# A change to a kernel

A Trainium2 kernel in Tile. Each change is traced through the code before it is run; then its result is given, and at the end why.

## The reference

~~~python
import math
import jax, jax.numpy as jnp
from jax import lax
import numpy as np
D_MODEL = 1024
BATCH = 1
SEQ = 512
DEPTH = 1
N_HEADS = 8
HEAD_DIM = 64
V_DIM = 2 * HEAD_DIM
QK_WIDTH = N_HEADS * 2 * HEAD_DIM
ATTN_WIDTH = N_HEADS * V_DIM
LRU_WIDTH = D_MODEL
LRU_BLOCKS = 8
LRU_BLOCK = LRU_WIDTH // LRU_BLOCKS
CONV_WIDTH = 4
LRU_C = 8.0
D_FF = 4 * D_MODEL
N_BUCKETS = 32
MAX_DISTANCE = 128
Q_BLOCK = 128
EPS = 1e-6
IN_WIDTH = 3 * QK_WIDTH // 2 * 0 + QK_WIDTH + QK_WIDTH + ATTN_WIDTH + 2 * LRU_WIDTH + 2 * D_MODEL
kernel_name = 'hybrid_diffattn_rglru_gated_block'
def rmsnorm(x, g):
    x32 = x.astype(jnp.float32)
    y = x32 * lax.rsqrt(jnp.mean(jnp.square(x32), axis=-1, keepdims=True) + EPS)
    return (y * g.astype(jnp.float32)).astype(x.dtype)
def rel_bucket(n):
    max_exact = N_BUCKETS // 2
    n = jnp.maximum(n, 0)
    nf = jnp.maximum(n, 1).astype(jnp.float32)
    large = max_exact + (jnp.log(nf / max_exact) / math.log(MAX_DISTANCE / max_exact)
                         * (N_BUCKETS - max_exact)).astype(jnp.int32)
    large = jnp.minimum(large, N_BUCKETS - 1)
    return jnp.where(n < max_exact, n, large)
def diff_attention(q, k, v, q_g, k_g, rel_bias, lam, subln_g, lambda_init):
    B, S = q.shape[0], q.shape[1]
    q = rmsnorm(q, q_g)
    k = rmsnorm(k, k_g)
    nb = S // Q_BLOCK
    qb = jnp.transpose(q.reshape(B, nb, Q_BLOCK, N_HEADS, 2, HEAD_DIM), (1, 0, 2, 3, 4, 5))
    k_pos = jnp.arange(S, dtype=jnp.int32)
    scale = HEAD_DIM ** -0.5
    bias_tab = rel_bias.astype(jnp.float32)
    def one_block(args):
        q_blk, blk = args
        q_pos = blk * Q_BLOCK + jnp.arange(Q_BLOCK, dtype=jnp.int32)
        rel = q_pos[:, None] - k_pos[None, :]
        bias = jnp.transpose(bias_tab[rel_bucket(rel)], (2, 0, 1))
        logits = jnp.einsum('bqhcd,bkhcd->bhcqk', q_blk, k).astype(jnp.float32) * scale
        logits = logits + bias[None, :, None]
        logits = jnp.where(rel >= 0, logits, -jnp.inf)
        p = jax.nn.softmax(logits, axis=-1)
        attn = p[:, :, 0] - lam * p[:, :, 1]
        return jnp.einsum('bhqk,bkhe->bqhe', attn.astype(v.dtype), v)
    out = lax.map(one_block, (qb, jnp.arange(nb, dtype=jnp.int32)))
    out = jnp.transpose(out, (1, 0, 2, 3, 4)).reshape(B, S, N_HEADS, V_DIM)
    out = rmsnorm(out, subln_g) * (1.0 - lambda_init)
    return out.reshape(B, S, ATTN_WIDTH)
def rg_lru_branch(xr, gr, conv_w, conv_b, w_a, b_a, w_x, b_x, lru_lambda):
    B, S, W = xr.shape
    gate = jax.nn.gelu(gr)
    xpad = jnp.pad(xr, ((0, 0), (CONV_WIDTH - 1, 0), (0, 0)))
    xc = conv_b
    for tap in range(CONV_WIDTH):
        xc = xc + xpad[:, tap:tap + S] * conv_w[tap]
    xblk = xc.reshape(B, S, LRU_BLOCKS, LRU_BLOCK)
    r = jax.nn.sigmoid(jnp.einsum('bsne,nef->bsnf', xblk, w_a) + b_a).reshape(B, S, W)
    i = jax.nn.sigmoid(jnp.einsum('bsne,nef->bsnf', xblk, w_x) + b_x).reshape(B, S, W)
    log_a = -LRU_C * r.astype(jnp.float32) * jax.nn.softplus(-lru_lambda.astype(jnp.float32))
    a = jnp.exp(log_a)
    mult = jnp.sqrt(-jnp.expm1(2.0 * log_a))
    b = mult * (i * xc).astype(jnp.float32)
    def combine(c1, c2):
        a1, b1 = c1
        a2, b2 = c2
        return a1 * a2, a2 * b1 + b2
    _, h = lax.associative_scan(combine, (a, b), axis=1)
    return (h.astype(xr.dtype)) * gate
def setup_inputs(seed: int = 0) -> dict:
    key = jax.random.key(seed)
    ks = jax.random.split(key, 24)
    f32 = jnp.float32
    nrm = lambda k, shape, scale: jax.random.normal(k, shape, f32) * scale
    gain = lambda k, shape: 1.0 + 0.05 * jax.random.normal(k, shape, f32)
    x = jax.random.normal(ks[0], (BATCH, SEQ, D_MODEL), f32)
    u = jax.random.uniform(ks[15], (DEPTH, LRU_WIDTH), f32, minval=0.9, maxval=0.999)
    a0 = u ** (1.0 / LRU_C)
    lru_lambda = jnp.log(a0) - jnp.log1p(-a0)
    return {
        'x': x,
        'norm_mix_g': gain(ks[1], (DEPTH, D_MODEL)),
        'w_in': nrm(ks[2], (DEPTH, D_MODEL, IN_WIDTH), D_MODEL ** -0.5),
        'q_norm_g': gain(ks[3], (DEPTH, HEAD_DIM)),
        'k_norm_g': gain(ks[4], (DEPTH, HEAD_DIM)),
        'lambda_q1': nrm(ks[5], (DEPTH, HEAD_DIM), 0.1),
        'lambda_k1': nrm(ks[6], (DEPTH, HEAD_DIM), 0.1),
        'lambda_q2': nrm(ks[7], (DEPTH, HEAD_DIM), 0.1),
        'lambda_k2': nrm(ks[8], (DEPTH, HEAD_DIM), 0.1),
        'subln_g': gain(ks[9], (DEPTH, V_DIM)),
        'conv_w': nrm(ks[10], (DEPTH, CONV_WIDTH, LRU_WIDTH), CONV_WIDTH ** -0.5),
        'conv_b': nrm(ks[11], (DEPTH, LRU_WIDTH), 0.02),
        'w_rg_a': nrm(ks[12], (DEPTH, LRU_BLOCKS, LRU_BLOCK, LRU_BLOCK), LRU_BLOCK ** -0.5),
        'b_rg_a': nrm(ks[13], (DEPTH, LRU_BLOCKS, LRU_BLOCK), 0.02),
        'w_rg_x': nrm(ks[14], (DEPTH, LRU_BLOCKS, LRU_BLOCK, LRU_BLOCK), LRU_BLOCK ** -0.5),
        'b_rg_x': nrm(ks[16], (DEPTH, LRU_BLOCKS, LRU_BLOCK), 0.02),
        'lru_lambda': lru_lambda,
        'w_proj_attn': nrm(ks[17], (DEPTH, ATTN_WIDTH, D_MODEL), ATTN_WIDTH ** -0.5),
        'w_proj_rnn': nrm(ks[18], (DEPTH, LRU_WIDTH, D_MODEL), LRU_WIDTH ** -0.5),
        'w_out': nrm(ks[19], (DEPTH, D_MODEL, D_MODEL), D_MODEL ** -0.5),
        'norm_mlp_g': gain(ks[20], (DEPTH, D_MODEL)),
        'w_up': nrm(ks[21], (DEPTH, D_MODEL, D_FF), D_MODEL ** -0.5),
        'w_down': nrm(ks[22], (DEPTH, D_FF, D_MODEL), D_FF ** -0.5),
        'rel_bias': nrm(ks[23], (N_BUCKETS, N_HEADS), 0.5),
    }
def reference(x, norm_mix_g, w_in, q_norm_g, k_norm_g, lambda_q1, lambda_k1, lambda_q2, lambda_k2,
              subln_g, conv_w, conv_b, w_rg_a, b_rg_a, w_rg_x, b_rg_x, lru_lambda,
              w_proj_attn, w_proj_rnn, w_out, norm_mlp_g, w_up, w_down, rel_bias):
    B, S, _ = x.shape
    offs = np.cumsum([QK_WIDTH, QK_WIDTH, ATTN_WIDTH, LRU_WIDTH, LRU_WIDTH, D_MODEL]).tolist()
    for l in range(DEPTH):
        lambda_init = 0.8 - 0.6 * math.exp(-0.3 * l)
        h = rmsnorm(x, norm_mix_g[l])
        proj = jnp.einsum('bsd,de->bse', h, w_in[l])
        q, k, v, xr, gr, g_attn, g_rnn = jnp.split(proj, offs, axis=-1)
        q = q.reshape(B, S, N_HEADS, 2, HEAD_DIM)
        k = k.reshape(B, S, N_HEADS, 2, HEAD_DIM)
        v = v.reshape(B, S, N_HEADS, V_DIM)
        lam = (jnp.exp(jnp.sum(lambda_q1[l].astype(jnp.float32) * lambda_k1[l].astype(jnp.float32)))
               - jnp.exp(jnp.sum(lambda_q2[l].astype(jnp.float32) * lambda_k2[l].astype(jnp.float32)))
               + lambda_init)
        attn_out = diff_attention(q, k, v, q_norm_g[l], k_norm_g[l], rel_bias, lam, subln_g[l], lambda_init)
        rnn_out = rg_lru_branch(xr, gr, conv_w[l], conv_b[l], w_rg_a[l], b_rg_a[l],
                                w_rg_x[l], b_rg_x[l], lru_lambda[l])
        y_attn = jnp.einsum('bse,ed->bsd', attn_out, w_proj_attn[l])
        y_rnn = jnp.einsum('bse,ed->bsd', rnn_out, w_proj_rnn[l])
        merged = jax.nn.sigmoid(g_attn) * y_attn + jax.nn.sigmoid(g_rnn) * y_rnn
        x = x + jnp.einsum('bsd,de->bse', merged, w_out[l])
        h2 = rmsnorm(x, norm_mlp_g[l])
        up = jnp.square(jax.nn.relu(jnp.einsum('bsd,df->bsf', h2, w_up[l])))
        x = x + jnp.einsum('bsf,fd->bsd', up, w_down[l])
    return x
_drawn_inputs = setup_inputs
def setup_inputs(seed=0):
    import zlib
    import numpy as np
    out = dict(_drawn_inputs(seed))
    spreads = {}
    factors = {'k_norm_g': 2.701, 'lambda_q1': 64.0, 'lambda_k2': 3.396, 'b_rg_a': 64.0, 'b_rg_x': 39.255}
    for name, (base, spread) in spreads.items():
        noise = np.random.default_rng([zlib.crc32(name.encode()), seed]).standard_normal(out[name].shape)
        drawn = base * np.exp(spread * noise) if base else spread * noise
        out[name] = __import__('jax').numpy.asarray(drawn.astype(out[name].dtype))
    for name, factor in factors.items():
        out[name] = (out[name] * factor).astype(out[name].dtype)
    return out
~~~

## The kernel

This version passes the check below. Parts that the changes do not touch are left out, as marked.

~~~python
import math
from contextlib import ExitStack
import numpy as np
import concourse.bass as bass
import concourse.tile as tile
from concourse import mybir
from concourse.masks import make_identity
from concourse._compat import with_exitstack
F32 = mybir.dt.float32
F32R = mybir.dt.float32r
I32 = mybir.dt.int32
AF = mybir.ActivationFunctionType
ALU = mybir.AluOpType
AX = mybir.AxisListType
ORDER = mybir.DependencyInfo(mybir.DependencyClass.NoSync, mybir.DependencyReason.DATA)
P = 128
S = 512
DM = 1024
NT = S // P
KT = DM // P
NH = 8
DFF = 4096
EPS = 1e-6
LAMBDA_INIT = 0.8 - 0.6 * math.exp(0.0)
NBUCKET = 32
TW = 640
MASKED = -1e30
C_CW, C_CB, C_BA, C_BX, C_LM, C_QG, C_KG, C_SG, C_G1, C_G2 = 0, 32, 40, 48, 56, 64, 65, 66, 67, 75
NSM = 83
@with_exitstack
def tile_block(ctx: ExitStack, tc: tile.TileContext, x, w_in, w_rga, w_rgx, w_pa, w_pr, w_o,
               w_up, w_dn, rel_bias, smalls, lamv, onehot, out):
    nc = tc.nc
    cp = ctx.enter_context(tc.tile_pool(name="cp", bufs=1))
    dp = ctx.enter_context(tc.tile_pool(name="dp", bufs=1, space=bass.MemoryType.DRAM))
    wp = ctx.enter_context(tc.tile_pool(name="wp", bufs=3))
    hp = ctx.enter_context(tc.tile_pool(name="hp", bufs=1))
    sm = ctx.enter_context(tc.tile_pool(name="sm", bufs=4))
    sm.tile([P, 16], F32, name="apart", bufs=1)
    es_ps = ExitStack()
    def psum_pool(name):
        es_ps.close()
        return es_ps.enter_context(tc.tile_pool(name=name, bufs=1, space=bass.MemoryType.PSUM, reuse_waits="tile"))
    pp = psum_pool("ppa")
    nb = {"acc": 3, "at": 5}
    last = {}
    class InOrder:
        def __init__(self, engine):
            self.engine = engine
        def __getattr__(self, op):
            f = getattr(self.engine, op)
            def go(*a, **k):
                ins = f(*a, **k)
                i = ins.ins if hasattr(ins, "ins") else ins
                if self.engine in last:
                    tc.add_manual_dep(i, last[self.engine], ORDER, reason="order")
                last[self.engine] = i.name
                return ins
            return go
    V, A, G, T = InOrder(nc.vector), InOrder(nc.scalar), InOrder(nc.gpsimd), nc.tensor
    def psum(tag):
        return pp.tile([P, 512], F32, tag=tag, name=tag, bufs=nb[tag])
    slots = [4]
    def weight_pair(shift, own=None):
        ts = [(own or wp).tile([P, 1024 + 64], F32R, tag=t, name=t, bufs=1 if own else 4) for t in ("whi", "wlo")]
        return [t[:, shift // 4:shift // 4 + 1024].rearrange("p (k c) -> p k c", k=4) for t in ts]
    class Weights:
        def __init__(self, ahead, raws):
            self.reqs, self.raw, self.units, self.shift = [], [], [], []
            self.pos, self.done, self.ahead, self.raws = 0, 0, ahead, raws
        def cols(self, w, c0, shift=0, k0=0, n=KT):
            for k0 in range(k0, k0 + n, 4):
                self.reqs.append((w[k0 // 4, c0 // 256], 4))
                self.shift.append(shift)
            return self
        def fetch(self):
            while len(self.raw) < min(len(self.reqs), len(self.units) + self.raws):
                src, a = self.reqs[len(self.raw)]
                raw = wp.tile([P, a, 1024 // a], F32, tag="wraw", name="wraw", bufs=2)
                nc.sync.dma_start(raw, src.rearrange("p (k c) -> p k c", k=a))
                self.raw.append(raw)
# ... lines 82 to 90 left out
            def rest():
                V.tensor_tensor(out=lo, in0=raw, in1=hi.bitcast(F32), op=ALU.subtract)
                self.raw[n] = None
                self.fetch()
# ... lines 95 to 98 left out
        def pump(self):
            if slots[0] > 0 and len(self.units) < min(len(self.reqs), self.pos + self.ahead):
                self.cast()
        def get(self):
            if len(self.units) == self.pos:
                self.cast()
            self.pos += 1
            return self.units[self.pos - 1]
        def free(self):
            slots[0] += 1
    def mm3(o, l, r, first, last):
        T.matmul(o, l[0], r[0], start=first, stop=False)
        T.matmul(o, l[0], r[1], start=False, stop=False)
        T.matmul(o, l[1], r[0], start=False, stop=last)
    def split(hi, lo, src, scale=None):
        if scale is None:
            A.copy(hi, src)
            V.tensor_tensor(out=lo, in0=src, in1=hi.bitcast(F32), op=ALU.subtract)
        else:
            A.activation(hi, src, AF.Copy, scale=scale)
            V.scalar_tensor_tensor(out=lo, in0=src, scalar=scale, in1=hi.bitcast(F32), op0=ALU.mult, op1=ALU.subtract)
# ... lines 120 to 156 left out
    def run(g):
        for _ in g:
            pass
    owed, going = [0.0], []
    def fill_in(filler, amount):
        owed[0] += amount
        while owed[0] > 0:
            got = next(filler, None)
            if got is None:
                owed[0] = 0.0
                break
            owed[0] -= got
    def chain(*gs):
        for g in gs:
            yield from g
    ident = cp.tile([P, P], F32, name="ident")
    make_identity(nc, ident)
    ones = cp.tile([P, 1], F32, name="ones")
    G.memset(ones, 1.0)
    mhalf = cp.tile([P, 16], F32, name="mhalf")
    G.memset(mhalf, -0.5)
    def rstd_of(dst, ss, n, width):
        t = sm.tile([P, width], F32, tag="ms", name="ms")
        V.tensor_scalar(out=t, in0=ss, scalar1=1.0 / n, scalar2=EPS, op0=ALU.mult, op1=ALU.add)
        G.tensor_tensor(out=dst, in0=t, in1=mhalf[:, :width], op=ALU.pow)
    class Halves:
        def __init__(self, name, skip):
            self.a = hp.tile([P, 14 * S + 16], F32R, tag="hT", name=name)[:, skip:skip + 14 * S].rearrange("p (k s) -> p k s", s=S)
            self.b = hp.tile([P, 2 * S + 48], F32R, tag="tail", name="tail")[:, :2 * S].rearrange("p (k s) -> p k s", s=S)
        def __getitem__(self, j):
            return Half(self, j)
    class Half:
        def __init__(self, both, j):
            self.both, self.j = both, j
        def __getitem__(self, at):
            k = 8 * self.j + at[1]
            return self.both.a[:, k, at[2]] if k < 14 else self.both.b[:, k - 14, at[2]]
    hT = Halves("hT", 16)
    smt = cp.tile([P, NSM], F32, name="smt")
    def h_act(k):
        return hT[0][:, k, :], hT[1][:, k, :]
    def h_tok(k, t):
        ts = slice(t * P, (t + 1) * P)
        return hT[0][:, k, ts], hT[1][:, k, ts]
    def tok_proj(bank, ws, t):
        b = bank[:, 256 * (t % 2):256 * (t % 2) + 256]
        for k in range(KT):
            w = ws[k // 4]
            mm3(b, h_tok(k, t), (w[0][:, k % 4, :], w[1][:, k % 4, :]), k == 0, k == KT - 1)
            if t == NT - 1 and k % 4 == 3:
                wa.free()
        wa.pump()
    OQ, OK_, OV, OX, OG, OGA, OGR = (j * DM for j in range(7))
# ... lines 210 to 232 left out
    stg = es_act.enter_context(tc.tile_pool(name="stg", bufs=1, side="right"))
    summed = [{p: dp.tile([P, 1024], F32, name=f"up{n}{p}") for p in ("M5", "M7", "M6", "M4")} for n in range(2, 8, 2)]
    def weight_sums(behind):
        t = stg.tile([P, 1024], F32, name="sum")
        G.tensor_copy(t[:, :1], behind[:, :1])
        for n in range(2, 8, 2):
            for blocks in (((0, None), (1, "M5"), (3, "M6"), (2, "M4")), ((1, None), (3, "M7"))):
                for b, p in blocks:
                    if p:
                        G.dma_start(t, w_up[n, b], accum_op=ALU.add)
                        G.dma_start(summed[n // 2 - 1][p], t)
                    else:
                        G.dma_start(t, w_up[n, b])
    es_act.enter_context(tc.tile_pool(name="pad", bufs=1, side="right")).tile([P, 24], F32, name="pad")
    actp = es_act.enter_context(tc.tile_pool(name="actp", bufs=16, side="right", reuse_waits="tile"))
    def unit(name, dt=F32R):
        return actp.tile([P, 2, S], dt, tag="unit", name=name)
    def gate_out(dst, j, ps, rb=None):
        u = unit("gate", F32)
        for c in range(2):
            src = ps[c]
            if rb is not None:
                src = u[:, c, :]
                V.tensor_tensor(out=src, in0=ps[c], in1=rb, op=ALU.mult)
            A.activation(u[:, c, :], src, AF.Tanh, scale=0.5)
            dst[2 * j + c] = u[:, c, :]
    with tc.tile_pool(name="p1", bufs=1) as p1:
        zero = p1.tile([P, 256], F32R, name="zero")
        V.memset(zero.bitcast(F32), 0.0)
        pw = psum("acc")
        I = InOrder(nc.tensor)
        for n in range(17):
            I.matmul(pw[:, :256], zero[:, :P], zero, start=True, stop=True)
        ssq = p1.tile([P, S], F32, name="ssq")
        xT = p1.tile([P, KT, S], F32, name="xT")
        hu = [p1.tile([P, KT, S], F32R, name=f"hu{z}", tag=f"hu{z}") for z in range(2)]
        raws = [[(wp if u else p1).tile([P, 4, 256], F32, name="wraw", tag="wraw", bufs=2) for u in range(2)] for z in range(2)]
        pieces = ((0, 1), (1, 2), (2, 4), (4, 6), (6, 8))
        def load_w(z, k0, k1):
            c0 = 256 * (k0 % 4)
            nc.sync.dma_start(raws[z][k0 // 4][:, k0 % 4:(k1 - 1) % 4 + 1, :],
                              w_in[k0 // 4, OGA // 256 + z][:, c0:c0 + 256 * (k1 - k0)].rearrange("p (k c) -> p k c", c=256))
        warm = cp.tile([P, 1], F32, name="warm")
# ... lines 276 to 285 left out
        ws = [[weight_pair(64) for u in range(2)] for z in range(2)]
        ps = [[psum("at"), psum("at")] for z in range(2)]
        for k0, k1 in pieces:
            u, kk = k0 // 4, slice(k0 % 4, (k1 - 1) % 4 + 1)
# ... lines 290 to 296 left out
            for k in range(k0, k1):
                sq = ssq if k == 0 else p1.tile([P, S], F32, tag="sq", name="sq", bufs=2)
# ... lines 299 to 301 left out
        def two(k, zs=(0, 1)):
            for z in zs:
                for c in range(2):
                    w = ws[z][k // 4]
                    cs = slice(c * P, (c + 1) * P)
                    mm3(ps[z][c], (w[0][:, k % 4, cs], w[1][:, k % 4, cs]), (hu[0][:, k, :], hu[1][:, k, :]), k == 0, k == KT - 1)
        for k in range(6):
            two(k)
        slots[0] = 2
        pr = psum("at")
        for t in range(NT):
            T.matmul(pr[:, t:t + 1], ssq[:, t * P:(t + 1) * P], ones, start=True, stop=True)
        rs = sm.tile([P, NT], F32, tag="rs4", name="rs4")
# ... lines 315 to 318 left out
        rb = p1.tile([P, S], F32, name="rb")
# ... lines 320 to 339 left out
    qg = cp.tile([P, 1], F32, name="qg")
    V.tensor_scalar(out=qg, in0=smt[:, C_QG:C_QG + 1], scalar1=0.125, scalar2=None, op0=ALU.mult)
    kg = smt[:, C_KG:C_KG + 1]
    sg = cp.tile([P, 1], F32, name="sg")
    V.tensor_scalar(out=sg, in0=smt[:, C_SG:C_SG + 1], scalar1=1.0 - LAMBDA_INIT, scalar2=None, op0=ALU.mult)
    hb = cp.tile([P, 16], F32, name="hb")
    V.tensor_scalar(out=hb, in0=smt[:, C_BA:C_BA + 16], scalar1=0.5, scalar2=None, op0=ALU.mult)
    lneg = cp.tile([P, 1], F32, name="lneg")
    sp = cp.tile([P, 2, KT], F32, name="sp")
    tdram = dp.tile([NH, TW], F32, name="tdram")
    trep = [dp.tile([1, P * TW], F32, name=f"trep{h}", tag=f"trep{h}") for h in range(NH)]
    rdram = dp.tile([NH, S], F32, name="rdram")
    es_at = ExitStack()
    wk = es_at.enter_context(tc.tile_pool(name="wk", bufs=1, reuse_waits="tile"))
    t2 = {n: wk.tile([P, 2], F32, name=n) for n in ("ls", "le")}
    t8 = [wk.tile([P, KT], F32, name=n) for n in ("ab", "e", "den", "s", "s2", "po", "tmp", "mxl")]
    wk.tile([P, 32], F32, name="apart2")
    halves = slice(0, 64), slice(64, P)
    toep = {}
    def toep_in(h):
        toep[h] = wk.tile([P, S], F32, tag="toep", name="toep", bufs=3)
        t0 = trep[h][0:1, :]
        nc.sync.dma_start(toep[h], bass.AP(tensor=t0.tensor, offset=t0.offset + 127, ap=[[TW - 1, P], [1, S]]))
    kl = [wk.tile([P, 2, S], F32R, tag=f"kl{n}", name=f"kl{n}") for n in range(3)]
# ... lines 364 to 366 left out
    PT = []
    for half in range(2):
        PT.append([wk.tile([P, 2 + 2 * half, 256], F32R, name=f"pt{half}{z}", tag=f"pt{half}{z}") for z in range(2)])
        for z in range(2):
            G.memset(PT[half][z][:, 1 + 2 * half, 0:P].bitcast(F32), 0.0)
    wk.tile([P, 16], F32, name="apart")
    def work(name):
        return wk.tile([P, S], F32, tag="pe", name=name, bufs=5)
    def bias_table():
# ... lines 376 to 381 left out
        rb = sm.tile([64, 32], F32, name="rbt", tag="rbt", bufs=1)
# ... lines 383 to 386 left out
        for (c0, n), o in zip(parts, ohs):
            ps = psum("at")
            T.matmul(ps[:32, :n], rb, o[:64, :n], start=True, stop=True)
            tb = work("tb")
# ... lines 391 to 399 left out
    def lam_diff(lt):
        lv = lt[:, :256].rearrange("p (a b c) -> p a b c", a=2, b=2)
        pv = lt[:, 256:384].rearrange("p (a c) -> p a c", a=2)
        V.tensor_tensor(out=pv, in0=lv[:, :, 0, :], in1=lv[:, :, 1, :], op=ALU.mult)
        ls, le = t2["ls"], t2["le"]
        V.tensor_reduce(out=ls, in_=pv, axis=AX.X, op=ALU.add)
        A.activation(le, ls, AF.Exp)
        V.scalar_tensor_tensor(out=lneg, in0=le[:, 1:2], scalar=-LAMBDA_INIT, in1=le[:, 0:1], op0=ALU.add, op1=ALU.subtract)
# ... lines 408 to 417 left out
        V.reciprocal(tmp, den)
        yield
        V.tensor_tensor(out=s, in0=e, in1=tmp, op=ALU.mult)
        yield
        V.tensor_tensor(out=s2, in0=s, in1=s, op=ALU.mult)
        yield
        for j in range(7, -1, -1):
            V.tensor_tensor(out=tmp, in0=po, in1=s2, op=ALU.mult)
            yield
            V.tensor_scalar(out=po, in0=tmp, scalar1=1.0 / (2 * j + 1), scalar2=None, op0=ALU.add)
            yield
        V.tensor_tensor(out=tmp, in0=po, in1=s, op=ALU.mult)
        yield
        V.scalar_tensor_tensor(out=den, in0=tmp, scalar=2.0, in1=mx, op0=ALU.mult, op1=ALU.add)
        yield
        V.tensor_scalar(out=sp[:, 0, :], in0=den, scalar1=-4.0, scalar2=None, op0=ALU.mult)
        V.tensor_scalar(out=sp[:, 1, :], in0=den, scalar1=2.0, scalar2=None, op0=ALU.mult)
        yield
    def qkv_pair(j, qk, v):
        def proj(o, bank):
            ws = [wa.get(), wa.get()]
            for t in range(NT):
                if t % 2 == 0:
                    bank.append(psum("acc"))
                tok_proj(bank[t // 2], ws, t)
                yield 2.6
        def normed_a(b, qn):
            n = wk.tile([P, S], F32, tag="qn", name="qn", bufs=4)
            A.activation(n, b, AF.Square)
            ss = sm.tile([P, 8], F32, tag="ss8", name="ss8")
            V.tensor_reduce(out=ss, in_=n.rearrange("p (g d) -> p g d", g=8), axis=AX.X, op=ALU.add)
            rs = sm.tile([P, 8], F32, tag="rs8", name="rs8")
            rstd_of(rs, ss, 64, 8)
            qn.append(n)
            return b, n, rs
        def normed_b(b, n, rs):
            V.tensor_tensor(out=n.rearrange("p (g d) -> p g d", g=8), in0=b.rearrange("p (g d) -> p g d", g=8),
                            in1=rs.rearrange("p (g o) -> p g o", o=1).broadcast_to([P, 8, 64]), op=ALU.mult)
        def turn(qi, qn, gsc, hh):
            ps = psum("at")
            for t in range(NT):
                c0 = 256 * (t % 2) + P * hh
                T.transpose(out=ps[:, t * P:(t + 1) * P], in_=qn[t // 2][:, c0:c0 + P], identity=ident)
            d = qk[hh, qi] = unit("qkT")
            def low(dst, c):
                V.scalar_tensor_tensor(out=dst, in0=ps[halves[c], :], scalar=gsc[halves[c], :], in1=d[halves[c], c, :].bitcast(F32), op0=ALU.mult, op1=ALU.subtract)
            def high(c, rows):
                A.activation(d[rows, c, :], ps[halves[c], :], AF.Copy, scale=gsc[halves[c], :])
            for c in range(2):
                high(c, halves[c])
            if qi == 0:
                for c in range(2):
                    low(d[halves[1 - c], c, :], c)
            else:
                kk = qk[hh, 2] = kl[(2 * j + hh) % 3]
                for c in range(2):
                    low(kk[halves[c], c, :], c)
                for c in range(2):
                    if j == hh == 0:
                        high(c, halves[1 - c])
                    else:
                        G.dma_start(d[halves[1 - c], c, :], d[halves[c], c, :])
        banks = {o: [] for o in (OQ, OK_, OV)}
        qn = {o: [] for o in (OQ, OK_)}
        pend, half = [], []
        for o, qi, gsc in ((OQ, 0, qg), (OK_, 1, kg), (OV, None, None)):
            for t, cost in enumerate(proj(o, banks[o])):
                half.append(None)
                ready = half.pop(0) if len(half) > 2 else None
                if ready:
                    normed_b(*ready)
                if t % 2 == 1:
                    b = banks[o][t // 2]
                    if o != OV:
                        half[-1] = normed_a(b, qn[o])
                    else:
                        vt = wk.tile([P, 2, 2, 256], F32R, tag="v", name="v", bufs=4)
                        split(vt[:, 0], vt[:, 1], b.rearrange("p (t c) -> p t c", t=2))
                        v.append(vt)
                if pend and t >= 2:
                    turn(*pend.pop(0))
                    cost += 0.45
                yield cost
                if j == 0 and o == OV and t == 0:
                    lam_diff(lt)
                if j == 0 and o != OQ:
                    next(bt)
            if o != OV:
                pend = [(qi, qn[o], gsc, 0), (qi, qn[o], gsc, 1)]
    def attention(fills, qks, vs, pads):
        st = {}
        def place(s):
            return s // NT, s % NT
        def logits(s):
            h, i = place(s)
            qk = qks[h // 2]
            qT = qk[h % 2, 0]
            N = max(256, P * (i + 1))
            lg = [psum("at"), psum("at")]
            for c in range(2):
                for z in (1, 2):
                    T.matmul(lg[c][:, :N], qT[:, c, i * P:(i + 1) * P], qk[h % 2, z][:, c, :N], start=z == 1, stop=z == 2)
            st[s] = lg
        def soft_a(s):
            h, i = place(s)
            n = P * (i + 1)
            lg = st[s]
            mx = sm.tile([P, 2], F32, tag="mx", name="mx")
            pe = [work("pe") for _ in range(2)]
            for c in range(2):
                V.tensor_tensor_reduce(out=pe[c][:, :n], in0=lg[c][:, :n], in1=toep[h][:, 384 - P * i:512], scale=1.0,
                                       scalar=-3e38, op0=ALU.add, op1=ALU.max, accum_out=mx[:, c:c + 1])
            nm = sm.tile([P, 2], F32, tag="nm", name="nm")
            V.tensor_scalar(out=nm, in0=mx, scalar1=-1.0, scalar2=None, op0=ALU.mult)
            if i == 0:
                st["sums", h] = sm.tile([P, 2, NT], F32, tag="sums", name="sums", bufs=3)
            sums = st["sums", h]
            for c in range(2):
                A.activation(pe[c][:, :n], pe[c][:, :n], AF.Exp, bias=nm[:, c:c + 1], accum_out=sums[:, c, i:i + 1])
            st[s] = pe
        def soft_b(s):
            h, i = place(s)
            n = P * (i + 1)
            pe, sums = st[s], st["sums", h]
            rc = sm.tile([P, 1], F32, tag="rc", name="rc")
            V.reciprocal(rc, sums[:, 1, i:i + 1])
            r2 = sm.tile([P, 1], F32, tag="r2", name="r2")
            V.scalar_tensor_tensor(out=r2, in0=sums[:, 0, i:i + 1], scalar=lneg, in1=rc, op0=ALU.mult, op1=ALU.mult)
            V.scalar_tensor_tensor(out=pe[0][:, :n], in0=pe[1][:, :n], scalar=r2, in1=pe[0][:, :n], op0=ALU.mult, op1=ALU.add)
            st[s] = pe[0]
        def turn(s):
            i = s % NT
            tp = psum("at")
            for b in range(i + 1):
                T.transpose(out=tp[:, b * P:(b + 1) * P], in_=st[s][:, b * P:(b + 1) * P], identity=ident)
            tv = tp[:, :P * (i + 1)].rearrange("p (b q) -> p b q", b=i + 1)
            half, qs = i // 2, slice((i % 2) * P, (i % 2) * P + P)
            pt = PT[half]
            hi, lo = (pt[z][:, :i + 1, qs] for z in range(2))
            A.copy(hi, tv)
            st["low", s] = lo, tv, hi
        def turn_low(s):
            lo, tv, hi = st["low", s]
            V.tensor_tensor(out=lo, in0=tv, in1=hi.bitcast(F32), op=ALU.subtract)
        def av(s):
            h, i = place(s)
            half = i // 2
            pt = PT[half]
            if half == 0:
                st["av", h] = psum("at")
            o = st["av", h]
            for k in range(i + 1):
                vt = vs[h // 2][k // 2]
                hh = h % 2
                mm3(o[:, 256 * half:256 * half + 256], (vt[:, 0, k % 2, P * hh:P * hh + P], vt[:, 1, k % 2, P * hh:P * hh + P]),
                    (pt[0][:, k, :], pt[1][:, k, :]), k == 0, k == i)
        def post_a(h):
            o = st["av", h]
            of = wk.tile([P, S], F32, tag="of", name="of", bufs=2)
            sq = wk.tile([P, S], F32, tag="osq", name="osq")
            A.copy(of, o)
            A.activation(sq, o, AF.Square)
            st["of", h] = of, sq
        def post_b(h):
            of, sq = st["of", h]
            ps = psum("at")
            for t in range(NT):
                T.matmul(ps[:, t:t + 1], sq[:, t * P:(t + 1) * P], ones, start=True, stop=True)
            s0 = st["sums", h][:, 0, :]
            se = sm.tile([P, NT], F32, tag="se", name="se", bufs=1)
            V.scalar_tensor_tensor(out=se, in0=s0, scalar=EPS, in1=s0, op0=ALU.mult, op1=ALU.mult)
            ms = sm.tile([P, NT], F32, tag="ms", name="ms")
            V.scalar_tensor_tensor(out=ms, in0=ps[:, :NT], scalar=1.0 / P, in1=se, op0=ALU.mult, op1=ALU.add)
            rs = sm.tile([P, NT], F32, tag="rs4", name="rs4")
            G.tensor_tensor(out=rs, in0=ms, in1=mhalf[:, :NT], op=ALU.pow)
            G.dma_start(rdram[h, :].rearrange("(p t) -> p t", p=P), rs)
        def post_c(h):
            rb_ = wk.tile([P, S], F32, tag="osq", name="rb")
            G.dma_start(rb_, rdram[h:h + 1, :].broadcast_to([P, S]))
            st["rb", h] = rb_
        def post_d(h):
            of = st["of", h][0]
            ov = of.rearrange("e (t p) -> e p t", t=NT)
            V.tensor_tensor(out=ov, in0=ov, in1=st["rb", h].rearrange("e (p t) -> e p t", t=NT), op=ALU.mult)
            aT[h] = unit("aT")
            split(aT[h][:, 0, :], aT[h][:, 1, :], of, sg)
        acts = {}
        def at(step, f, *a):
            acts.setdefault(step, []).append((f, a))
        for s in range(NH * NT):
            h, i = place(s)
            at(s, logits, s)
            at(s, soft_a, s)
            at(s + 1, soft_b, s)
            at(s + 2, turn, s)
            at(s + 2, turn_low, s)
            if i % 2 == 1:
                at(s + 3, av, s)
            if i == 3:
                at(s + 3, post_a, h)
                at(s + 4, post_b, h)
                at(s + 5, post_c, h)
                at(s + 7, post_d, h)
        for h in range(3, NH):
            at(NT * (h - 3) + 6, toep_in, h)
        order = [toep_in, post_d, post_c, post_b, av, post_a, turn, logits, soft_a, soft_b, turn_low]
        for step in sorted(acts):
            j = step // (2 * NT)
            if step >= 37:
                wb.pump()
            if step == 30:
                wa.ahead = wa.raws = 1
            if step == 36:
                wb.fetch()
            if step % (2 * NT) == 0 and j < NH // 2:
                run(fills[j])
                owed[0] = 0.0
            while step == NT * NH + 6 and going:
                next(ga)
            for f, a in sorted(acts[step], key=lambda z: order.index(z[0])):
                f(*a)
            next(bt, None)
            next(spg, None)
            if step < NT * NH + 6:
                fill_in(fills[min(j + 1, NH // 2)], pads[min(j, NH // 2)])
    def rnn_chunk(j, rp):
        def w2(name, dt=F32, bufs=2):
            return rp.tile([P, S], dt, tag=name, name=name, bufs=bufs)
        graw = rp.tile([P, 2, 2, P], F32, tag="graw", name="graw")
        for z, wsrc in enumerate((w_rga, w_rgx)):
            nc.sync.dma_start(graw[:, z], wsrc[2 * j:2 * j + 2].rearrange("n e f -> e n f"))
        gw = [rp.tile([P, 2, 2, P], F32R, tag=f"gw{z}", name=f"gw{z}") for z in range(2)]
        c1 = math.sqrt(2.0 / math.pi)
        d = [dict() for _ in range(2)]
        both = range(2)
        cw = lambda tap, c: smt[:, C_CW + 8 * tap + 2 * j + c:C_CW + 8 * tap + 2 * j + c + 1]
        def conv(px):
            def head():
                split(gw[0], gw[1], graw)
                for c in both:
                    t = 2 * j + c
                    d[c]["xc"] = w2("xc")
                    A.activation(d[c]["xc"], px[c], AF.Identity, scale=cw(3, c), bias=smt[:, C_CB + t:C_CB + t + 1])
                if j == 0:
                    weight_sums(d[0]["xc"])
            def tap(n):
                sh = 3 - n
                for c in both:
                    xc = d[c]["xc"]
                    V.scalar_tensor_tensor(out=xc[:, sh:], in0=px[c][:, :S - sh], scalar=cw(n, c), in1=xc[:, sh:], op0=ALU.mult, op1=ALU.add)
            def tail():
                for c in both:
                    d[c]["x2"] = w2("xh", F32R), w2("xl", F32R)
                    split(*d[c]["x2"], d[c]["xc"])
            return [head] + [lambda n=n: tap(n) for n in range(3)] + [tail]
        def gelu(pg):
            def a():
                for c in both:
                    d[c]["q"] = w2("q")
                    A.activation(d[c]["q"], pg[c], AF.Square)
                for c in both:
                    V.tensor_scalar(out=d[c]["q"], in0=d[c]["q"], scalar1=0.044715 * c1, scalar2=c1, op0=ALU.mult, op1=ALU.add)
            def b():
                for c in both:
                    V.tensor_tensor(out=d[c]["q"], in0=pg[c], in1=d[c]["q"], op=ALU.mult)
                for c in both:
                    A.activation(d[c]["q"], d[c]["q"], AF.Tanh)
            def e():
                for c in both:
                    V.scalar_tensor_tensor(out=d[c]["q"], in0=d[c]["q"], scalar=1.0, in1=pg[c], op0=ALU.add, op1=ALU.mult)
            return [a, b, e]
        def gates(cs):
            for c in cs:
                t = 2 * j + c
                th = []
                for z in range(2):
                    ps = psum("at")
                    mm3(ps, (gw[0][:, z, c, :], gw[1][:, z, c, :]), d[c]["x2"], True, True)
                    tt = w2(f"tt{z}")
                    A.activation(tt, ps, AF.Tanh, scale=0.5, bias=hb[:, 8 * z + t:8 * z + t + 1])
                    th.append(tt)
                d[c]["th"] = th
                ae = d[c]["ae"] = w2("ae")
                A.activation(ae, th[0], AF.Exp, scale=sp[:, 0, t:t + 1], bias=sp[:, 0, t:t + 1])
                A.activation(th[0], th[0], AF.Tanh, scale=sp[:, 1, t:t + 1], bias=sp[:, 1, t:t + 1])
        def lru():
            def a():
                for c in both:
                    w, ae = d[c]["th"][0], d[c]["ae"]
                    V.scalar_tensor_tensor(out=w, in0=ae, scalar=1.0, in1=w, op0=ALU.add, op1=ALU.mult)
            def b():
                for c in both:
                    w, ae = d[c]["th"][0], d[c]["ae"]
                    V.scalar_tensor_tensor(out=ae, in0=w, scalar=2.0, in1=w, op0=ALU.subtract, op1=ALU.mult)
                for c in both:
                    A.activation(d[c]["ae"], d[c]["ae"], AF.Sqrt, scale=-0.25)
            def e():
                for c in both:
                    V.scalar_tensor_tensor(out=d[c]["th"][1], in0=d[c]["th"][1], scalar=1.0, in1=d[c]["xc"], op0=ALU.add, op1=ALU.mult)
            def f():
                for c in both:
                    w = d[c]["th"][0]
                    A.activation(w, w, AF.Identity, scale=-1.0, bias=ones)
            def g():
                for c in both:
                    V.tensor_tensor(out=d[c]["th"][1], in0=d[c]["th"][1], in1=d[c]["ae"], op=ALU.mult)
            def h():
                for c in both:
                    V.tensor_tensor_scan(out=d[c]["ae"], data0=d[c]["th"][0], data1=d[c]["th"][1], initial=0.0, op0=ALU.mult, op1=ALU.add)
            def i():
                for c in both:
                    V.scalar_tensor_tensor(out=d[c]["q"], in0=d[c]["q"], scalar=0.5, in1=d[c]["ae"], op0=ALU.mult, op1=ALU.mult)
            def k():
                for c in both:
                    t = 2 * j + c
                    R[t] = rp.tile([P, 2, S], F32R, tag="R", name="R", bufs=8)
                    split(R[t][:, 0, :], R[t][:, 1, :], d[c]["q"])
            return [e, a, b, f, g, h, i, k]
        return conv, gelu, gates, lru
    def gate(dst, js):
        for j in js:
            yield from cols_proj(wa, h_act, lambda ps: gate_out(dst, j, ps), nb["at"] == 5)
    def y_attn():
        for j in range(4):
            def done(ps, j=j):
                for c in range(2):
                    d = tga[2 * j + c]
                    V.scalar_tensor_tensor(out=d, in0=d, scalar=1.0, in1=ps[c], op0=ALU.add, op1=ALU.mult)
            yield from cols_proj(wa, lambda k: (aT[k][:, 0, :], aT[k][:, 1, :]), done)
    def y_rnn(mh):
        act = lambda k: (R[k][:, 0, :], R[k][:, 1, :])
        firsts = []
        for j in range(4):
            def done(ps, j=j):
                for c in range(2):
                    t = 2 * j + c
                    m = tgr[t]
                    V.scalar_tensor_tensor(out=m, in0=m, scalar=1.0, in1=ps[c], op0=ALU.add, op1=ALU.mult)
                    V.tensor_tensor(out=m, in0=m, in1=tga[t], op=ALU.add)
                    mT[t] = mh[0][:, t, :], mh[1][:, t, :]
                    split(mT[t][0], mT[t][1], m, 0.5)
            if j < 2:
                firsts.append(done)
            else:
                yield from cols_proj(wb, act, done)
            if j == 1:
                ps = [[psum("acc"), psum("acc")] for _ in firsts]
                for u in range(2):
                    for b, f in zip(ps, firsts):
                        hi, lo = wb.get()
                        for k in range(4):
                            for c in range(2):
                                cs = slice(c * P, (c + 1) * P)
                                mm3(b[c], (hi[:, k, cs], lo[:, k, cs]), act(4 * u + k), u == k == 0, u == 1 and k == 3)
                            if k == 3:
                                wb.free()
                                if u == 1:
                                    f(b)
                            wb.pump()
                            yield 1.3
    ga = chain(gate(tga, [3]), gate(tgr, range(4)))
    bt = bias_table()
    next(bt)
    lt = work("lt")
    nc.sync.dma_start(lt[:, :256].rearrange("p (a b c) -> p a b c", a=2, b=2),
                      lamv.rearrange("(o a b c) -> o a b c", o=1, a=2, b=2).broadcast_to([P, 2, 2, 64]))
    spg = softplus()
    qks, vs = [{} for _ in range(4)], [[] for _ in range(4)]
    attention([qkv_pair(j, qks[j], vs[j]) for j in range(4)] + [ga], qks, vs, [3.6] * 4 + [2.8])
    while going:
        next(ga)
    wb.pump()
    es_at.close()
    pp = psum_pool("ppb")
    nb = {"acc": 6, "at": 2}
    with tc.tile_pool(name="rp", bufs=1, reuse_waits="tile") as rp:
        fill = chain(ga, y_attn())
        side = []
        spare = [0]
        def tick(cost):
            fill_in(fill, cost * 0.35)
            if len(wa.units) == len(wa.reqs):
                wb.ahead = wb.raws = 2
                wb.pump()
            spare[0] += 1
            while side and spare[0] > 0:
                spare[0] -= 1
                side.pop(0)()
            spare[0] = min(spare[0], 1)
        keep = []
        pend = None
        for j in range(4):
            conv, gelu, gates, lru = rnn_chunk(j, rp)
            for n, cost in enumerate(cols_proj(wb, h_act, keep.append)):
                if pend and n == 2:
                    pend[0]((0,))
                if pend and n == 4:
                    pend[0]((1,))
                    side.extend(pend[1]())
                    pend = None
                tick(cost)
            side[:0] = conv(keep.pop())
# ... lines 820 to 838 left out
    fin = ctx.enter_context(tc.tile_pool(name="fin", bufs=1, reuse_waits="tile"))
    h2 = fin.tile([P, 16 * 1024 + 64], F32R, name="h2")
    onesr = h2[:, :1]
    h2 = h2[:, 48:48 + 16 * 1024].rearrange("p (r i f s) -> p r i f s", r=2, i=4, f=8)
    x2 = fin.tile([P, KT, S], F32, name="x2")
    for k in range(0, KT, 2):
        nc.sync.dma_start(x2[:, k:k + 2, :], x[:, k * S:(k + 2) * S].rearrange("p (k s) -> p k s", s=S))
    r2 = fin.tile([P, S], F32, name="r2")
    scratch = fin.tile([P, 4, S], F32, tag="us1", name="scratch")
# ... lines 848 to 850 left out
    def hi_part(dst, src):
        A.copy(dst[:, 0], src)
    def lo_part(dst, src):
        V.tensor_tensor(out=dst[:, 1], in0=src, in1=dst[:, 0].bitcast(F32), op=ALU.subtract)
    def sums_to(fs, a21, a11, a22, a12):
        for m, (x, y, op) in enumerate(((a21, a22, ALU.subtract), (fs[:, 0], a11, ALU.subtract), (a11, a21, ALU.subtract), (a12, fs[:, 1], ALU.add))):
            V.tensor_tensor(out=fs[:, m], in0=x, in1=y, op=op)
    def merged(j):
        def done(ps):
            q = fin.tile([P, 4, 256], F32, tag="q", name="q")
# ... lines 861 to 868 left out
            def sums():
                fs = fin.tile([P, 4, 256], F32, tag="fs", name="fs")
                sums_to(fs, *(q[:, m] for m in (1, 0, 3, 2)))
                hi_part(d[:, :, 4:8], fs)
                late.append(lambda: lo_part(d[:, :, 4:8], fs))
            def squares():
                for c in range(2):
                    t = 2 * j + c
                    sq = ssq if t == 0 else scratch[:, 2 + t % 2, :]
                    A.activation(sq, x2[:, t, :], AF.Square)
                    if t:
                        late.append(lambda sq=sq: V.tensor_tensor(out=ssq, in0=ssq, in1=sq, op=ALU.add))
            owing.extend((squares, sums) if j == 3 else (sums, squares))
        return cols_proj(wb, lambda k: mT[k], done)
    FORM = {"M1": 0, "M4": 1, "M2": 2, "M5": 3, "M6": 4, "M7": 5, "M3": 6}
# ... lines 884 to 886 left out
    def products(kind, a, order=ORDER7, first=3, lead=()):
        steps.extend((kind, a, p, q) for q in (range(first), range(first, 4)) for p in lead)
        steps.extend((kind, a, p, every) for p in order if p not in lead)
    I = InOrder(nc.tensor)
# ... lines 891 to 914 left out
    def load():
        while n_load[0] < min(len(loads), n_free[0] + 4):
            n = n_load[0]
            if n >= 2 and len(wb.raw) < len(wb.reqs):
                break
            what, src = loads[n]
            t = fin.tile([P, 4, 256], F32, tag="rx", name="raw", bufs=2) if n % 4 < 2 else wp.tile([P, 4, 256], F32, tag="wraw", name="raw", bufs=2)
            nc.sync.dma_start(t, src.rearrange("p (k c) -> p k c", k=4))
            raw[what] = t
            n_load[0] += 1
    def drop(what):
        dead.add(what)
        while n_free[0] < n_load[0] and loads[n_free[0]][0] in dead:
            n_free[0] += 1
        load()
    def can_cast():
        load()
        n = len(units)
        if n == len(ops) or slots[0] == 0:
            return False
        kind, a, p = ops[n]
        return all((kind, a, q) in raw for q in (uses[p] if kind == "dn" else (p,)))
    added, cast = set(), set()
    def plus(n):
        if n in added or n >= len(ops):
            return
        kind, a, p = ops[n]
        if kind == "dn" and p in ("M5", "M6"):
            x, y = (raw.get((kind, a, q)) for q in uses[p])
            if x is None or y is None:
                return
            V.tensor_tensor(out=x, in0=x, in1=y, op=ALU.add)
        added.add(n)
    def cast_hi():
        n = len(units)
        plus(n)
        slots[0] -= 1
        kind, a, p = ops[n]
        src = raw[kind, a, uses[p][0] if kind == "dn" else p]
        own = n % 5 == 4
        hi, lo = weight_pair((0 if own else 64) if kind != "pl" else 192 if own else 0, fin if own else None)
        A.copy(hi, src)
        units.append((hi, lo))
        half.append((hi, lo, src, ops[n]))
# ... lines 959 to 975 left out
    def ahead():
        if half:
            cast_lo()
        if can_cast():
            cast_hi()
    finished, freed = set(), [0]
    def finish(o):
        finished.add(o)
        while freed[0] < len(ops) and ops[freed[0]] in finished:
            freed[0] += 1
            slots[0] += 1
    clk, due = [0.0], []
    def later(us, f):
        due.append((clk[0] + us, f))
    def tick(us):
        clk[0] += us
        for d in sorted(due, key=lambda d: d[0]):
            if d[0] <= clk[0]:
                due.remove(d)
                d[1]()
    two = lambda b: b.rearrange("p (u s) -> p u s", u=2)
    forms, quads = [None] * 8, {}
    def begin(n):
        if n % 2:
            t = fin.tile([P, 7168 + 64], F32R, tag="us1", name="us")[:, 48:48 + 7168]
        else:
            t = hp.tile([P, 7168], F32R, tag="hT", name="us")
        forms[n] = t.rearrange("p (r f h s) -> p r f h s", r=2, f=7, h=2)
    def squared(q, a, b, src=None):
        A.activation(q[:, a:b], q[:, a:b] if src is None else src, AF.Relu)
        A.activation(q[:, a:b], q[:, a:b], AF.Square)
    def part(n, which, f0, f1, src, u=slice(0, 2)):
        return lambda: which(forms[n][:, :, f0:f1, u], src)
    def total(n, fs, *ms, u=slice(0, 2)):
        q = quads[n][0][:, :, u]
        fs = [f[:, :, u] for f in fs]
        for m in ms:
            x, y, op = ((q[:, 0], q[:, 2], ALU.subtract), (fs[0][:, 0], q[:, 1], ALU.subtract), (q[:, 1], q[:, 0], ALU.subtract), (q[:, 3], fs[0][:, 1], ALU.add))[m]
            V.tensor_tensor(out=fs[m // 2][:, m % 2], in0=x, in1=y, op=op)
    def rests():
        return hp.tile([P, 2, 2, 256], F32, tag="tail", name="fs"), fin.tile([P, 2, 2, 256], F32, tag="fs", name="fs")
    def up_out(n, p, X, Y, Z):
        if p == "M1":
            begin(n)
            snap = fin.tile([P, 2, 256], F32, tag="fs", name="snap")
            A.copy(snap, two(Y))
            quads[n] = fin.tile([P, 4, 2, 256], F32, tag="q", name="q"), snap
# ... lines 1023 to 1049 left out
    def plain_out(n, c, u, ps):
        odd = n % 2
        if c == u == 0:
            begin(n)
            quads[n] = fin.tile([P, 4, 2, 256], F32, tag="q", name="q"), None
# ... lines 1055 to 1100 left out
                    def scaled(o=o, t=t, u=u, s=s):
                        V.tensor_tensor(out=o, in0=o, in1=r2[:, s].rearrange("p (o s) -> p o s", o=1).broadcast_to([P, u.stop - u.start, 256]), op=ALU.mult)
                        nc.sync.dma_start(out[(t + u.start) * P:(t + u.stop) * P, s].rearrange("(u p) s -> p u s", p=P), o)
                    later(9.0, scaled) if m == 0 else scaled()
    s2 = hp.tile([P, 2, S], F32R, tag="tail", name="s2")
    def sums2():
        split(s2[:, 0], s2[:, 1], ssq)
    def norm2():
        ps = psum("acc")
        for z in range(2):
            I.matmul(ps, onesr.broadcast_to([P, P]), s2[:, z], start=z == 0, stop=z == 1)
        V.tensor_scalar(out=r2, in0=ps, scalar1=1.0 / DM, scalar2=EPS, op0=ALU.mult, op1=ALU.add)
        for t in range(KT):
            later(1.0 + 2.2 * t, lambda t=t: V.tensor_tensor(out=x2[:, t, :], in0=x2[:, t, :], in1=r2, op=ALU.mult))
        later(66.0, lambda: V.reciprocal(r2, r2))
# ... lines 1116 to 1137 left out
    for n, (kind, a, p, pairs) in enumerate(steps):
# ... lines 1139 to 1167 left out
        X, Y, Z = banks[kind, a]
# ... lines 1169 to 1197 left out
def _onehot():
    d = 511 - np.arange(TW)
    n = np.maximum(d, 0)
    nf = np.maximum(n, 1).astype(np.float32)
    large = 16 + (np.log(nf / np.float32(16)) / np.float32(math.log(8.0)) * np.float32(16)).astype(np.int32)
    b = np.where(n < 16, n, np.minimum(large, NBUCKET - 1))
    oh = np.zeros((64, TW), np.float32)
    for y in range(TW):
        oh[b[y] if d[y] >= 0 else NBUCKET, y] = 1.0
    return oh
def kernel(**inputs):
# ... lines 1209 to 1212 left out
    smalls = np.concatenate([
        pt(g["conv_w"][0]), pt(g["conv_b"]), pt(g["b_rg_a"].reshape(1, DM)), pt(g["b_rg_x"].reshape(1, DM)), pt(g["lru_lambda"]),
        np.tile(g["q_norm_g"][0], 2).reshape(P, 1), np.tile(g["k_norm_g"][0], 2).reshape(P, 1), g["subln_g"][0].reshape(P, 1), pt(g["norm_mix_g"]), pt(g["norm_mlp_g"])], axis=1)
# ... lines 1216 to 1224 left out
    for name, a in ins.items():
        a = np.ascontiguousarray(a)
        arrays[f"in_{name}_dram"] = a
        args.append(nc.dram_tensor(f"in_{name}_dram", a.shape, mybir.dt.from_np(a.dtype), kind="ExternalInput").ap())
    args.append(nc.dram_tensor("out_0_dram", (DM, S), F32, kind="ExternalOutput").ap())
# ... lines 1230 to 1234 left out
~~~

## The check

Each version is built for the chip and then run in the instruction-level simulator with its race detector on. The run must end, and the outputs must be finite and agree with the reference within bounds. A version can fail by a data race, a semaphore race, a deadlock, NaN or inf, wrong values, a read of memory that it has not written, or a refusal by the build. The simulator fills memory that was never written with NaN and refuses most reads of bytes that still belong to an earlier tile. Tile gives a tile its slot at its first write; tiles of one tag take their slots in the order in which the code first writes them, while other ready work may be reordered; a deadlock over slots is found when the kernel is built.

## Change 1, to the kernel above

~~~diff
--- before.py
+++ after.py
@@ -615,8 +615,8 @@
                 at(s + 3, av, s)
             if i == 3:
                 at(s + 3, post_a, h)
-                at(s + 4, post_b, h)
-                at(s + 5, post_c, h)
+                at(s + 5, post_b, h)
+                at(s + 6, post_c, h)
                 at(s + 7, post_d, h)
         for h in range(3, NH):
             at(NT * (h - 3) + 6, toep_in, h)
~~~

### Trace

1. One hunk, in `attention`. `post_b(h)` moves from `s + 4` to `s + 5`, and `post_c(h)` from `s + 5` to `s + 6`. `post_a` stays at `s + 3` and `post_d` at `s + 7`. Touched: PSUM tag `at` (post_b's `ps`), wk tag `osq` (`sq`, `rb`), sm tags `sums`, `se`, `ms`, `rs4`, DRAM `rdram`, and the key set of `acts`.

2. Steps for head h, with s = 4h+3: post_a at 4h+6, post_b at 4h+8 (was 4h+7), post_c at 4h+9 (was 4h+8), post_d at 4h+10. For h=0: 6, 8, 9, 10. For h=3: 18, 20, 21, 22. For h=7: 34, 36, 37, 38. `st["of", h]` and `st["rb", h]` are each set before they are read; post_d still follows post_c by one whole step.

3. `osq` has one slot. Does head h+1's `sq` meet head h's `rb`? Post_a(h+1) runs at 4h+10, the same step as post_d(h). The sort uses `order = [toep_in, post_d, post_c, post_b, av, post_a, ...]`, so post_d comes first. The first-write sequence is sq(h) at 4h+6, rb(h) at 4h+9, sq(h+1) at 4h+10. The reader of sq(h), post_b's matmuls, comes at 4h+8, before rb is written. The reader of rb(h), post_d's multiply, precedes sq(h+1)'s Square. The rotation is as before and cannot cycle.

4. `of` has two slots: of(h) lives from 4h+6 to 4h+10, and of(h+1) begins at 4h+10. Two suffice.

5. `sums` has three slots. Sums(h) is created at step 4h, sums(h+1) at 4h+4, sums(h+2) at 4h+8, sums(h+3) at 4h+12. Post_b(h) reads sums(h) at 4h+8, ahead of soft_a in `order`. The slot is not wanted again until 4h+12.

6. `at` has five slots. Post_b now shares step 4h+8 with av(h+1), whose s = 4h+5 opens `st["av", h+1]`. At step 8 the order is: post_b's `ps`, av's `o`, turn's `tp`, two logits banks, which is five tiles even with nothing released. `ps` is read by the `ms` instruction, on V ahead of soft_a and turn_low, so it needs nothing later. When the step's fill runs, only `o` remains of these. The previous step's tiles were read by soft_a and turn_low of that step, already ahead on V. No circular wait arises.

7. `rdram`: post_b writes row h by `G.dma_start(rdram[h, :]...)` and post_c reads it. The Trainium skill says that two DMAs on one queue are not ordered and that the reader needs the completion semaphore. Here `rdram` is a tile of pool `dp`, so the write-then-read dependency is tracked, and the order of the two calls is unchanged. This closes.

8. `sorted(acts)` visits only existing keys. Before, the late keys were 34, 35, 36, 38. Now post_b(6) is at 32, post_c(6) at 33, and the keys are 34, 36, 37, 38. Step 35 vanishes and 37 appears. Steps 30, 32 and 36 with special actions all still exist. The number of `fill_in` calls before 38 is the same, so `ga` receives the same allowance.

9. At step 37 `if step >= 37: wb.pump()` now fires once more, before the step's `ga` fill. Can wb's early unit starve wa? `pump` requires `slots[0] > 0` and `len(self.units) < ... self.pos + self.ahead`. Step 30 sets wa to one ahead and one raw. The later `wb.ahead = wb.raws = 2` in `tick` implies a smaller earlier setting, though the construction is left out. Step 36 has fetched the raw, and `rest` drops a raw before fetching the next: one for wa and one for wb fit `wraw`'s two. At step 38 the old code already pumped wb with `going` possibly non-empty, and the next phase interleaves wa and wb the same way. `cast` and `cols_proj` are partly unseen; nothing printed shows a slot overrun.

10. `unit` slots: aT is made in post_d, at unchanged steps; the `gate` fill moves only from 35 to 37 with no other unit created between. `se`, `ms`, `rs4` are all used inside post_b. No operand, shape or engine changes.

11. Weighing: no value changes and each reused slot's readers still precede its next writer. The riskiest new access is post_c's later write of `rb` into the single `osq` slot, closed by post_d standing before post_a in `order`. The residual risk is the extra wb pump at step 37. The forecast is a pass.

Verdict before the run: it passes the check (chance of passing: 90 in 100).

### Result

The version passed the check.

## Why change 1 passed

A near version produced NaN or inf:

~~~text
NonfiniteError: rdram_471 has 65536 nan elements, 100%
~~~

From that version to this one:

~~~diff
--- before.py
+++ after.py
@@ -617,5 +617,5 @@
                 at(s + 3, post_a, h)
                 at(s + 5, post_b, h)
-                at(s + 5, post_c, h)
+                at(s + 6, post_c, h)
                 at(s + 7, post_d, h)
         for h in range(3, NH):
~~~

The easiest place to break is the handoff through `rdram`: `post_b` writes row h by `G.dma_start(rdram[h, :]...)`, and `post_c` reads it back over all partitions into `rb_`. Within one step the calls are sorted by `order = [toep_in, post_d, post_c, post_b, ...]`, so `post_c` runs before `post_b`. The write is therefore traced before the read only when `post_c` has a later step. `at(s + 6, post_c, h)` against `at(s + 5, post_b, h)` gives that: steps 8 and 9 for head 0, 36 and 37 for head 7. `post_d` at `s + 7` still follows.

The near version had both at `s + 5`. There `post_c(0)` reads row 0 at step 8 before anything has written it. Its broadcast covers P × S = 128 × 512 = 65536 elements, exactly the count in "65536 nan elements, 100%". The message names `rdram`, and only this line differs.

The rule comes from the code: the sort key, and dependencies that follow the order in which the code makes the calls. That unwritten memory holds NaN is the simulator's rule. The single `osq` slot also survives, since `post_d(h)` precedes `post_a(h+1)` in `order`.

On a chip. No chip run of this version is shown, and a pass in the simulator leaves that open.

The trace in hindsight. The forecast was right. No step that the verdict rests on is false. Step 8 lists step 32 among those with special actions, but there j is 4, so `j < NH // 2` fails and only the amount given to `fill_in` changes, from 3.6 to 2.8; nothing hangs on it. Step 2, which sets `post_b` at 4h+8 and `post_c` at 4h+9, decides the case together with step 7's "the order of the two calls is unchanged". Step 7 does not say that `order` would reverse the two within one step, so the margin of exactly one step, the thing the near version lost, goes unnamed; the last step calls the `osq` slot the riskiest access instead. Steps 3, 6 and 8 recount correctly: one `osq` slot in turn, five `at` tiles at step 8, late keys 34, 36, 37, 38. Step 9 rested on the left-out lines of `cast` and `cols_proj`; the pass settles its doubt about the extra `wb.pump()` at step 37 for the build and the simulator.

To carry over. When calls are moved between steps of a schedule that sorts each step by a fixed list, check whether a producer and its consumer land in one step, and which of them the list puts first.
